# A change to a kernel

A Trainium2 kernel in raw Bass. Each change is traced through the code before it is run; then its result is given, and at the end why.

## The inputs

From the reference program:

~~~python
D_MODEL = 1024
BATCH = 1
SEQ = 512
DEPTH = 2
N_MIXERS = 4
D_FF = 2816
NORM_EPS = 1e-6
N_SUBLAYERS = 3
N_ADA = 3 * N_SUBLAYERS
POOL_WINDOWS = (2, 4, 8, 16)
POOL_GROUP = D_MODEL // len(POOL_WINDOWS)
POOL_MAX_W = max(POOL_WINDOWS)
FOX_HEADS = 16
FOX_HEAD_DIM = D_MODEL // FOX_HEADS
FOX_BLOCK = 128
S5_GROUP = 16
S5_GROUPS = D_MODEL // S5_GROUP
S5_STATE = 64
S5_DT_MIN = 1e-3
S5_DT_MAX = 1e-1
CONV_WIDTH = 3
LAYERS_PER_MIXER = tuple(len(range(m, DEPTH, N_MIXERS)) for m in range(N_MIXERS))
HEAD_DIM = 64
A_HEADS = 8
B_HEADS = 4
DILATED_CONFIGS = ((128, 1), (512, 4), (2048, 16))
MAX_WINDOW = 2048
Q_BLOCK = 128
A_WIDTH = A_HEADS * HEAD_DIM
B_QK_WIDTH = B_HEADS * 2 * HEAD_DIM
B_V_WIDTH = B_HEADS * 2 * HEAD_DIM
ATTN_IN = 3 * A_WIDTH + 2 * B_QK_WIDTH + B_V_WIDTH
ATTN_OUT = A_WIDTH + B_V_WIDTH
ATTN_SPLITS = (A_WIDTH, 2 * A_WIDTH, 3 * A_WIDTH, 3 * A_WIDTH + B_QK_WIDTH, 3 * A_WIDTH + 2 * B_QK_WIDTH)
LRU_WIDTH = D_MODEL
LRU_BLOCKS = 8
def setup_inputs(seed=0):
    out = dict(first_inputs(seed))
    for name, value in second_inputs(seed + 1).items():
        if name != "x":
            out[name + "_2"] = value
    return out
def setup_inputs(seed=0):
    import zlib
    import numpy as np
    out = dict(_drawn_inputs(seed))
    spreads = {}
    factors = {'norm_g': 3.893,
     'pool_scale': 3.228,
     'fox_q_gain': 8.0,
     'fox_k_gain': 8.0,
     'attn_norm_2': 3.626,
     'a_q_norm_2': 32.708,
     'a_k_norm_2': 40.372,
     'b_q_norm_2': 7.292,
     'b_k_norm_2': 7.352,
     'b_sub_norm_2': 157.857,
     'b_lam_q1_2': 32.448,
     'b_lam_k1_2': 200.0,
     'rec_norm_2': 20.439,
     'rec_conv_b_2': 13.783,
     'rec_gate_a_b_2': 58.646,
     'rec_gate_x_b_2': 57.278,
     'ffn_norm_2': 18.45,
     'ffn_conv_b_2': 31.924}
    for name, (base, spread) in spreads.items():
        noise = np.random.default_rng([zlib.crc32(name.encode()), seed]).standard_normal(out[name].shape)
        drawn = base * np.exp(spread * noise) if base else spread * noise
        out[name] = __import__('jax').numpy.asarray(drawn.astype(out[name].dtype))
    for name, factor in factors.items():
        out[name] = (out[name] * factor).astype(out[name].dtype)
    return out
~~~

## The kernel

This version passes the check below. Parts that the changes do not touch are left out, as marked.

~~~python
from contextlib import ExitStack, nullcontext
import numpy as np
import concourse.bass as bass
from concourse import mybir
F32, F32R, BF16, I32 = mybir.dt.float32, mybir.dt.float32r, mybir.dt.bfloat16, mybir.dt.int32
ALU = mybir.AluOpType
ACT = mybir.ActivationFunctionType
S, D, KT = 512, 1024, 8
DFF, FFN2 = 2816, 3072
NSUB = 6
ADA = 3 * D
EPS = 1e-6
RING = 4
HEADS, HD = 16, 64
MASKED = -1e30
RSQRT_SEED = float(0x5F3759DF)
SEG = [0, 128, 384, 768, 1280]
PAIRS = HEADS // 2
# ... lines 19 to 26 stand in the diff
SUM_SLOT, LAST_SLOT = 3, 2
BAND = 144
NBAND = 4 * 2 * BAND
NADA = 24
ADA_RING = 3
LOG1P = [1 / 3, 1 / 5, 1 / 7, 1 / 9, 1 / 11, 1 / 13, 1 / 15]
_COLS = [("adab", NSUB * 24), ("ng", NSUB * KT), ("pscale", KT), ("attn_norm", KT), ("rec_norm", KT),
# ... lines 34 to 94 left out
    for st, after in zip(plan, plan[1:] + [None]):
# ... lines 96 to 99 left out
def build(nc, A, out, upto=None):
    plan, NCH = make_plan(upto)
    ctx = ExitStack()
    with ctx:
# ... lines 104 to 111 left out
        HH = sb("HH", [128, KT, S], F32R)
        HL = sb("HL", [128, KT, S], F32R)
# ... lines 114 to 122 left out
        with ExitStack() as temps:
            WK = sb("WK", [128, 4, S], F32, temps)
# ... lines 125 to 128 left out
        PTS = sb("PTS", [128, 20, 128])
# ... lines 130 to 143 left out
        gains = sb("gains", [128, 8])
# ... lines 145 to 148 left out
        RS = sb("RS", [128, 2, 4])
        pst = sb("pst", [128, 2, 4])
        QB = arena[:, 0:4096].rearrange("p (k t) -> p k t", k=KT)
        KB = arena[:, 4096:8192].rearrange("p (k t) -> p k t", k=KT)
        VB = arena[:, 8192:12288].rearrange("p (k c) -> p k c", k=4)
# ... lines 154 to 159 left out
        OT = accf[:, 5120:6144].rearrange("p (s q w) -> p s q w", s=2, q=4)
        OT_flat = lambda pair: OT[:, pair % 2, :, :].rearrange("p q w -> p (q w)")
        TB = [TBb[:, :], piece[:, 0:1280], TBa[:, 0, :], TBa[:, 1, :]]
        SQ_JUNK = piece[:, 1280:1536].bitcast(BF16).rearrange("p (q w) -> p q w", q=4)
        ZT = arena[:, 0:4096].rearrange("p (a c) -> p a c", a=4)
# ... lines 165 to 179 left out
        PS = [ctx.enter_context(nc.psum_tensor(f"PS{i}", [128, 4, 512], F32)) for i in range(2)]
        def plain(fox, i):
            return fox or i >= COMBINED
        def tile_of(fox, i):
            return i if fox else SECOND[i]
        def before(pair, a, b):
# ... lines 186 to 192 stand in the diff
        raw_full = [sem(f"raw_full{r}") for r in range(RING)]
        ada0_in = [sem(f"ada0_in{i}") for i in range(8)]
        ada_in = [sem(f"ada_in{i}") for i in range(ADA_RING)]
        bias_in = [sem(f"bias_in{i}") for i in range(4)]
        hi_done, lo_done, chunk_used, bank_free = (sem(n) for n in (
            "hi_done", "lo_done", "chunk_used", "bank_free"))
# ... lines 199 to 214 left out
        score_done, s_ready, p_ready, tr_done, pt_act, pt_vec = (sem(n) for n in (
            "score_done", "s_ready", "p_ready", "tr_done", "pt_act", "pt_vec"))
        pv_done, pv_read, sub_normed, o_turned, o_hi, o_ready = (sem(n) for n in (
            "pv_done", "pv_read", "sub_normed", "o_turned", "o_hi", "o_ready"))
        bias_masked, rz_ready, combined, sub_summed, rz_spread, rz_copied = (sem(n) for n in (
            "bias_masked", "rz_ready", "combined", "sub_summed", "rz_spread", "rz_copied"))
        pool_step, sub_root = (sem(n) for n in ("pool_step", "sub_root"))
# ... lines 222 to 243 left out
        def _(sp):
# ... lines 245 to 248 left out
            sp.dma_start(condb, A["params"][0:1, NCOL + NBAND:].broadcast_to((128, D))).then_inc(par_in, 16)
# ... lines 250 to 277 left out
        def _(pl):
# ... lines 279 to 289 left out
            for st in plan:
                if st["kind"] == "attend":
                    if st["fox"]:
                        pl.wait_ge(cum_done, 1)
                        for qt in range(4):
                            pl.dma_start(negcum[:, SEG[qt]:SEG[qt + 1]], HT[0:HEADS, 0, 0:128 * (qt + 1)]).then_inc(cum_out, 16)
# ... lines 296 to 303 left out
                            h, slot = 2 * tile_of(st["fox"], i) + u, 2 * (pair % 2) + u
# ... lines 305 to 341 left out
        def _(act):
# ... lines 343 to 350 left out
            def split_until(n):
                while at["split"] < min(n, NCH):
                    split(at["split"])
                    at["split"] += 1
# ... lines 355 to 386 left out
            def pair_exp(pair, i, rounds):
                n = 0
                for rnd, qts in enumerate(ROUNDS):
                    for u in range(2):
                        for qt in qts:
# ... lines 392 to 399 left out
                            F(seg, seg, ACT.Exp, bias=NM[:, slot, qt:qt + 1], scale=-1.0,
                              accum_out=Z[:, slot, qt:qt + 1]).then_inc(p_ready, 1)
            def hidden_group(st, e, g, c_end, cv, j, dt, it):
# ... lines 403 to 405 left out
                else:
                    for t in range(4):
# ... lines 408 to 413 left out
                        F(WK[:, t, :], PS[g % 2][:, t, :], ACT.Identity, bias=b, scale=w2).then_inc(conv_base, 1)
                    act.wait_ge(bank_free, g + 1 + it * 2)
                    F(SG[:, :, :], WK[:, 0:2, :], ACT.Gelu_apprx_tanh).then_inc(gate_act, 1)
                if st["conv"] is None:
                    act.wait_ge(bank_free, g + 1 + it * 2)
# ... lines 419 to 421 left out
                F(dst, PR[:, :, :], ACT.Copy).then_inc(act_hi, 1)
            for st in plan:
                kind, c, g = st["kind"], st["c"], st["g"]
                if kind == "norm":
# ... lines 426 to 429 left out
                    for i in range(KT):
# ... lines 431 to 433 left out
                        else:
                            act.wait_ge(bank_free, g + 1)
                        if st["s"] is not None:
                            F(HH[:, k, :], HT[:, k % 2, :], ACT.Identity,
                              bias=mod[:, st["s"], k:k + 1]).then_inc(hh_done, 1)
                        else:
                            F(HH[:, k, :], HT[:, k % 2, :], ACT.Copy).then_inc(hh_done, 1)
# ... lines 441 to 465 left out
                elif kind == "poolmix":
                    for part in range(2):
                        act.wait_ge(chunk_used, c + part + 1)
                        F(ZT[:, 0:2, 512 * part:512 * part + 512], PS[(g + part) % 2][:, 0:2, :], ACT.Copy).then_inc(mixed, 1)
# ... lines 470 to 475 left out
                elif kind == "attproj":
                    def square_hi(idx, t):
                        act.wait_ge(qk_square, idx + 1)
                        F(SH[:, t, :], WK[:, t, :], ACT.Copy).then_inc(qk_hi, 1)
                    for i in range(4):
# ... lines 481 to 490 left out
                        for t in range(4):
                            F(dst[:, t, :], PS[g % 2][:, t, :], ACT.Copy).then_inc(act_step, 1)
# ... lines 493 to 498 left out
                        for p in range(2):
                            if p == 0:
                                act.wait_ge(qk_var, q + 1)
                            else:
                                act.wait_ge(bank_free, g + 1)
                            F(PR[:, :, :], SG[:, :, :], ACT.Abs_reciprocal_sqrt).then_inc(qk_root, 1)
                            split_until(c_end + RING + 2 + p)
                            if p == 0 or i == 3:
                                act.wait_ge(qk_done, 2 * q + p + 1)
# ... lines 508 to 514 stand in the diff
                elif kind == "attend":
                    p0, fox = st["a"] // 2, st["fox"]
                    for i in range(PAIRS + 2):
                        if 1 <= i < PAIRS:
                            pair_exp(p0 + i, i, (0,))
                        if 2 <= i <= PAIRS + 1 and plain(fox, i - 2):
                            act.wait_ge(rz_spread, before(p0 + i - 1, 1, 0))
                            if not fox:
                                act.wait_ge(o_turned, min(i - 3, COMBINED))
                            F(OT_flat(p0 + i - 2), attend_bank(7, g), ACT.Copy).then_inc(rz_copied, 1)
                        if 1 <= i < PAIRS:
# ... lines 526 to 532 stand in the diff
                                act.wait_ge(pv_done, b)
                            m = 0
                            for r, (bank, mine) in enumerate(t_rounds(fox, i - 1)):
                                n = min(4, 10 * (1 + plain(fox, i - 1)) - m)
                                if mine:
                                    act.wait_ge(tr_done, before(b, 5, 3) + r + 1)
                                    F(PTS[:, m:m + n, :], attend_bank(bank, g)[:, 0:128 * n], ACT.Copy).then_inc(pt_act, 1)
                                m += n
                        if 1 <= i < PAIRS:
                            pair_exp(p0 + i, i, (2,))
                        if 2 <= i <= PAIRS + 1:
                            b = p0 + i - 2
                            act.wait_ge(pv_read, b + 1)
# ... lines 546 to 551 stand in the diff
                                    F(SQ_JUNK[:, qt, :], OT[:, b % 2, qt, :], ACT.Square, accum_out=SZ[:, b % 2, qt:qt + 1])\
                                        .then_inc(sub_summed, 1)
                elif kind == "rec":
                    c0, g0 = c, g
                    def rec_base(t):
                        col = COL["recconv"] + t * 5
                        F(WK[:, t % 4, :], PS[(g0 + t // 4) % 2][:, t % 4, :], ACT.Identity, bias=par[:, col + 4:col + 5],
                          scale=par[:, col + 3:col + 4]).then_inc(rc_base, 1)
                    def rec_hi(t):
                        act.wait_ge(rc_conv, t + 1)
                        F(AH[:, t, :], WK[:, t % 4, :], ACT.Copy).then_inc(rc_hi, 1)
# ... lines 563 to 577 left out
                    for h in range(2):
                        cg, tiles = c0 + 8 + 5 * h, range(4 * h, 4 * h + 4)
                        for i in range(2):
# ... lines 581 to 591 left out
                            act.wait_ge(bank_free, g)
                            act.sem_inc(bank_free, 1)
                            g += 1
                        split_until(cg + RING + 1)
                        for t in tiles:
                            if h == 1:
                                act.wait_ge(y_done, t - 3)
                            F(lru_t(t), lru_r(t), ACT.Tanh, scale=sp4[:, 7, t:t + 1]).then_inc(tanh_done, 1)
                        split_until(cg + 1 + RING + 1)
                        for t in tiles:
                            act.wait_ge(tanh_done, t + 1)
                            F(lru_r(t), lru_r(t), ACT.Exp, scale=sp4[:, 5, t:t + 1]).then_inc(exp_done, 1)
# ... lines 604 to 609 left out
                        if h == 1:
                            for t in range(4):
                                act.wait_ge(y_done, t + 1)
                                act.wait_ge(y_prod, t + 1)
                                F(HH[:, t, :], gelu_at(0)[:, t, :], ACT.Copy).then_inc(y_hi, 1)
                        F(gelu_at(h), PS[g % 2][:, :, :], ACT.Gelu_apprx_tanh).then_inc(gelu_ready, 1)
                        act.wait_ge(gelu_ready, h + 1)
                        act.sem_inc(bank_free, 1)
                        split_until(cg + 5 + RING)
                        g += 1
                    for t in range(4, KT):
                        act.wait_ge(y_prod, t + 1)
                        F(HH[:, t, :], gelu_at(1)[:, t - 4, :], ACT.Copy).then_inc(y_hi, 1)
                elif kind == "finish":
                    for a in (0, 2):
                        act.wait_ge(xt_done, KT + 2 + a)
                        F(XOUT[:, a, 512:D], PS[(g + 1) % 2][:, a, :], ACT.Copy).then_inc(out_act, 1)
                elif kind == "start":
                    for k in range(KT):
                        act.wait_ge(xt_done, k + 1)
                        F(X[:, k, :], PS[k // 4][:, k % 4, :], ACT.Copy).then_inc(x_ready if k % 4 < 3 else bank_free, 1)
# ... lines 631 to 634 left out
        def _(dve):
            at = dict(split=0, step=0, ada=0)
            TT, TS, STT = nc.vector.tensor_tensor, nc.vector.tensor_scalar, nc.vector.scalar_tensor_tensor
# ... lines 638 to 641 left out
            def split(c, dc=0):
                r = c % RING
                dve.wait_ge(hi_done, dc + (c + 1))
                TT(wl[:, r, :], raw[:, r, :], wh[:, r, :].bitcast(F32), ALU.subtract).then_inc(lo_done, 1)
            def split_until(n):
                while at["split"] < min(n, NCH):
                    split(at["split"])
                    at["split"] += 1
            def rsqrt(y, v, t, last=None):
                link(TS(y.bitcast(I32), v.bitcast(I32), -0.5, RSQRT_SEED, ALU.mult, ALU.add))
                for i in range(3):
                    link(TT(t, v, y, ALU.mult))
                    link(STT(t, t, -0.5, y, ALU.mult, ALU.mult))
# ... lines 655 to 705 left out
            def ada0_done(k, n):
                dve.wait_ge(ada0_step, 2 * (k + n))
                scale = mod[:, 0, 8 + k:8 + k + n]
# ... lines 709 to 759 left out
            def pair_scores(pair, i, fox, g, rounds):
                if 0 in rounds and i >= 2:
                    dve.wait_ge(tr_done, before(pair - 1, 5, 3))
                for rnd, qts in enumerate(ROUNDS):
                    for u in range(2) if rnd in rounds else ():
                        slot = 2 * (pair % 2) + u
                        if rnd == 0 and fox:
                            dve.wait_ge(bias_masked, 2 * pair + u + 1)
                        elif rnd == 0:
                            dve.wait_ge(bias_in[slot], 16 * (4 + i // 2 + 1))
                        dve.wait_ge(score_done, 6 * pair + 2 * rnd + u + 1)
                        for qt in qts:
                            w, o = 128 * (qt + 1), (128 if qt == 2 else 0)
                            nc.vector.tensor_tensor_reduce(
                                SP_[:, slot, SEG[qt]:SEG[qt + 1]], attend_bank(u + 2 * (rnd == 1), g)[:, o:o + w],
                                TB[slot][:, SEG[qt]:SEG[qt + 1]], -1.0, 3e38,
                                ALU.add, ALU.min, NM[:, slot, qt:qt + 1]).then_inc(s_ready, 1)
            def pair_sums(pair, i, fox):
                slot = 2 * (pair % 2)
                dve.wait_ge(p_ready, 8 * pair + 8)
                if plain(fox, i):
                    nc.vector.reciprocal(rz[:, slot:slot + 2, :], Z[:, slot:slot + 2, :]).then_inc(rz_ready, 1)
                    return
                link(nc.vector.reciprocal(rz[:, slot:slot + 2, :], Z[:, slot:slot + 2, :]))
                link(TS(rz[:, slot + 1, :], rz[:, slot + 1, :], lam[:, 5:6], None, ALU.mult))
                TT(rz[:, slot + 1, :], rz[:, slot + 1, :], Z[:, slot, :], ALU.mult).then_inc(rz_ready, 1)
                dve.wait_ge(rz_ready, pair + 1)
                for qt in (3, 2, 1, 0):
                    first, second = (SP_[:, slot + u, SEG[qt]:SEG[qt + 1]] for u in range(2))
                    STT(first, second, rz[:, slot + 1, qt:qt + 1], first, ALU.mult, ALU.add).then_inc(combined, 1)
# ... lines 790 to 813 left out
            for st in plan:
# ... lines 815 to 823 left out
                elif kind == "norm":
# ... lines 825 to 845 left out
                    for k in range(KT):
# ... lines 847 to 849 left out
                        STT(HT[:, k % 2, :], X[:, k, :], gain, ps[:, 2, :], ALU.mult, ALU.mult)\
                            .then_inc(ht_done if k < 7 else bank_free, 1)
# ... lines 852 to 896 left out
                elif kind == "poolmix":
                    gate, nm = mod[:, st["s"], 16:24], st["next"]
                    for part in range(2):
# ... lines 900 to 903 left out
                        dve.sem_inc(bank_free, 1)
                        split_until(c + part + 1 + RING)
                    for k in range(KT):
                        dve.wait_ge(pooled, k + 1)
                        x = X[:, k, :]
                        STT(x, PS[(g + 2 + k // 4) % 2][:, k % 4, :], gate[:, k:k + 1], x, ALU.mult, ALU.add)\
                            .then_inc(x_ready if k % 4 < 3 else bank_free, 1)
# ... lines 911 to 917 left out
                elif kind == "attproj":
                    for i in range(4):
                        c += 4
                        if st["fox"] and i == 0:
# ... lines 922 to 928 left out
                            TT(z, w, mn, ALU.min).then_inc(f_neg, 1)
# ... lines 930 to 934 left out
                            link(STT(p, w, -2.0, m, ALU.mult, ALU.add))
                            nc.vector.tensor_tensor_scan(HT[0:HEADS, 0, :], ones[0:HEADS, 0:1].broadcast_to((HEADS, S)), p,
# ... lines 937 to 940 left out
                        gain = gains[:, attn_scales(st["fox"])[i]:attn_scales(st["fox"])[i] + 1]
                        for t in range(4):
                            dve.wait_ge(qk_hi, 4 * q + t + 1)
                            TT(SL[:, t, :], WK[:, t, :], SH[:, t, :].bitcast(F32), ALU.subtract).then_inc(qk_lo, 1)
                        for p in range(2):
                            dve.wait_ge(qk_stat, 4 * q + 2 * p + 2)
                            TS(SG[:, :, :], PS[g % 2][:, 2 * p:2 * p + 2, :], 1.0 / HD, EPS, ALU.mult, ALU.add)\
                                .then_inc(qk_var if p == 0 else bank_free, 1)
                            dve.wait_ge(qk_root, 2 * q + p + 1)
                            y, t = PR[:, :, :], WK[:, 2 * p:2 * p + 2, :]
                            link(TT(t, SG[:, :, :], y, ALU.mult))
                            link(STT(t, t, -0.5, y, ALU.mult, ALU.mult))
                            link(STT(t, t, 1.5, y, ALU.add, ALU.mult))
                            d = dst[:, 2 * p:2 * p + 2, :]
                            STT(d, d, gain, t, ALU.mult, ALU.mult).then_inc(qk_done, 1)
                            split_until(c + RING + 2 + p)
                        g += 1
                    split_until(c + 4 + RING - 1)
                    dve.wait_ge(chunk_used, c + 4)
# ... lines 960 to 966 stand in the diff
                    dve.sem_inc(bank_free, 1)
                    split_until(c + 8 + RING)
                elif kind == "attend":
# ... lines 970 to 983 stand in the diff
                            dve.wait_ge(pv_done, b + 1)
                            if plain(fox, i - 2):
                                o = OT_flat(b)
                                dve.wait_ge(rz_copied, before(b + 1, 1, 0))
                                TT(o, attend_bank(6, g), o, ALU.mult).then_inc(pv_read, 1)
                            else:
                                if i >= 4:
                                    dve.wait_ge(o_turned, i - 3)
                                TT(OT[:, b % 2, :, :], attend_bank(6, g).rearrange("p (q w) -> p q w", q=4),
                                   rz[:, 2 * (b % 2), :].unsqueeze(2).broadcast_to((128, 4, 128)), ALU.mult)\
# ... lines 994 to 1003 stand in the diff
                            if b >= 1:
                                dve.wait_ge(pv_done, b)
                            m = 0
                            for r, (bank, on_act) in enumerate(t_rounds(fox, i - 1)):
                                n = min(4, 10 * (1 + plain(fox, i - 1)) - m)
                                if not on_act:
                                    dve.wait_ge(tr_done, before(b, 5, 3) + r + 1)
                                    nc.vector.tensor_copy(PTS[:, m:m + n, :], attend_bank(bank, g)[:, 0:128 * n])\
                                        .then_inc(pt_vec, 1)
                                m += n
                        if 2 <= i <= PAIRS + 1 and plain(fox, i - 2):
                            k = tile_of(fox, i - 2)
                            dve.wait_ge(o_hi, p0 + FINISHED[fox][i - 2])
                            TT(HL[:, k, :], OT_flat(p0 + i - 2), HH[:, k, :].bitcast(F32), ALU.subtract)\
                                .then_inc(o_ready if i - 2 < KT - 1 else bank_free, 1)
                elif kind == "rec":
                    c0 = c
                    def y_lo(tiles):
                        for t in tiles:
                            dve.wait_ge(y_hi, t + 1)
                            TT(HL[:, t, :], gelu_at(t // 4)[:, t % 4, :], HH[:, t, :].bitcast(F32), ALU.subtract)\
                                .then_inc(o_ready, 1)
                    def rec_tap(t, tap):
# ... lines 1027 to 1032 left out
                        STT(y, PS[(g0 + t // 4) % 2][:, t % 4, 0:S - sh], par[:, col:col + 1], y, ALU.mult, ALU.add)\
                            .then_inc(rc_tap if tap else rc_conv, 1)
                    def rec_lo(t):
                        dve.wait_ge(rc_hi, t + 1)
                        TT(AL[:, t, :], WK[:, t % 4, :], AH[:, t, :].bitcast(F32), ALU.subtract).then_inc(rc_ready, 1)
# ... lines 1038 to 1043 left out
                    dve.sem_inc(bank_free, 1)
# ... lines 1045 to 1053 left out
                    dve.sem_inc(bank_free, 1)
                    rec_lo(KT - 1)
                    for h in range(2):
                        cg = c0 + 8 + 5 * h
                        split_until(cg + 1 + RING)
                        for t in range(4 * h, 4 * h + 5):
                            if t < 4 * h + 4:
# ... lines 1061 to 1064 left out
                                STT(lru_a(t), lru_r(t), 1.0, lru_t(t), ALU.add, ALU.mult).then_inc(t_read, 1)
                                dve.wait_ge(t_read, t + 1)
                                link(TS(lru_a(t), lru_a(t), -1.0, 1.0, ALU.mult, ALU.add))
                            if t > 4 * h:
                                u = t - 1
                                dve.wait_ge(root_done, u + 1)
                                link(STT(lru_r(u), lru_r(u), 1.0, lru_t(u), ALU.add, ALU.mult))
                                dve.wait_ge(ix_done, 2 * u + 2)
                                link(TT(lru_r(u), lru_r(u), lru_i(u), ALU.mult))
# ... lines 1074 to 1081 left out
                        for t in range(4):
# ... lines 1083 to 1085 left out
                            TT(gel, lru_i(4 * h + t), gel, ALU.mult).then_inc(y_prod, 1)
# ... lines 1087 to 1094 left out
        def _(pe):
            MM = nc.tensor.matmul
            def unit(c, half, g, operands, first, last, dc=0, swap=False, lo_after=None, signal=None):
# ... lines 1098 to 1102 left out
                if lo_after:
# ... lines 1104 to 1107 left out
                    for j in range(4):
                        mm = MM(PS[g % 2][:, j, :], weights(wh, j), operands(j)[1], start=False, stop=last)
                else:
                    for j in range(4):
# ... lines 1112 to 1117 left out
                        for i, (l, x) in enumerate(trio):
                            mm = MM(PS[g % 2][:, j, :], l, x, start=(first and i == 0), stop=(last and i == 2))
                if half == 1:
                    mm.then_inc(chunk_used, 1)
                elif signal:
                    mm.then_inc(signal, 1)
            def group(c, g, n, tiles, ready=None, inserts=None, dc=0, dg=0, swap=False, skip_after=99):
                if g >= 2:
                    pe.wait_ge(bank_free, dg + (g - 1))
# ... lines 1127 to 1137 left out
            def keep_busy(g, n):
                for _ in range(n):
                    MM(PS[g % 2][:, 3, :], identb[:, :], maskb[:, :].unsqueeze(1).broadcast_to((128, 4, 128)),
                       start=True, stop=True, skip_group_check=True)
            def square_sums(nm, slot):
# ... lines 1143 to 1146 left out
                for a in range(4):
                    mm = MM(PS[nm["g"] % 2][:, 0, a:a + 1], WK[:, slot, 128 * a:128 * a + 128], ones[:, 0:1],
                            start=(slot == SUM_SLOT and a == 0), stop=(slot == LAST_SLOT), skip_group_check=True)
                if slot == LAST_SLOT:
                    mm.then_inc(sq_used, 1)
            def turn_back(g, half):
                pe.wait_ge(bank_free, g - 1 + half)
                for a in range(4):
                    for k in range(4):
                        mm = nc.tensor.transpose(PS[(g + half) % 2][:, a, 128 * k:128 * k + 128],
                                                 X[:, 4 * half + k, 128 * a:128 * a + 128], ident[:, :])
                    if half or a == 3:
                        mm.then_inc(xt_done, 1)
            def tilewise(st, c, g, nt, operand, ready=None):
                nm = st["next"]
                pe.wait_ge(bank_free, g - 1)
                for b in range(4 * nt):
# ... lines 1164 to 1166 left out
                    if nm and b == (2 * nt if nt > 2 else 4 * nt - 1):
                        pe.wait_ge(bank_free, nm["g"] - 1)
# ... lines 1169 to 1176 left out
                    for i, (l, x) in enumerate(((wh[:, r, w], xh), (wh[:, r, w], xl), (wl[:, r, w], xh))):
                        mm = MM(PS[g % 2][:, j, :], l, x, start=(k == 0 and i == 0), stop=(k == nt - 1 and i == 2))
                    if b % 8 == 7:
                        mm.then_inc(chunk_used, 1)
                if nm and nt == 2:
                    square_sums(nm, SUM_SLOT)
            def score_mms(pair, k, g, rounds):
                for rnd, qts in enumerate(ROUNDS):
                    for qt in qts if rnd in rounds else ():
                        w, o = 128 * (qt + 1), (128 if qt == 2 else 0)
                        for u in range(2):
                            rows = slice(64 * u, 64 * u + 64)
                            mm = MM(attend_bank(u + 2 * (rnd == 1), g)[:, o:o + w], QB[rows, k, 128 * qt:128 * qt + 128],
                                    KB[rows, k, 0:w], start=True, stop=True, skip_group_check=True)
                            if qt == qts[-1]:
                                mm.then_inc(score_done, 1)
            def value_mms(pair, i, fox, g):
                bank, slot, col = attend_bank(6, g), 2 * (pair % 2), 128 * tile_of(fox, i)
# ... lines 1195 to 1200 stand in the diff
                                    rz[:, slot + u, qt:qt + 1].broadcast_to((128, 64)), ident[:, :],
                                    start=True, stop=True, skip_group_check=True)
                    mm.then_inc(rz_spread, 1)
                pe.wait_ge(pt_vec, before(pair + 1, 3, 1))
                if plain(fox, i):
                    for kt in range(4):
                        for u in range(2):
                            at_, n = 10 * u + KT_AT[kt], 4 - kt
                            mm = MM(bank[64 * u:64 * u + 64, 128 * kt:512], VB[:, kt, col + 64 * u:col + 64 * u + 64],
                               PTS[:, at_:at_ + n, :].rearrange("p n q -> p (n q)"), start=(kt == 0), stop=(kt == 3),
                               skip_group_check=True)
                else:
                    for qt in range(4):
                        for kt in range(qt + 1):
                            mm = MM(bank[:, 128 * qt:128 * qt + 128], PTS[:, KT_AT[kt] + qt - kt, :], VB[:, kt, col:col + 128],
                                    start=(kt == 0), stop=(kt == qt), skip_group_check=True)
                mm.then_inc(pv_done, 1)
            def transposes(pair, i, fox, g):
                if plain(fox, i):
                    pe.wait_ge(p_ready, 8 * pair + 8)
                    blocks = [(u, kt, qt) for u in range(2) for kt, qt in BLOCKS]
                else:
# ... lines 1223 to 1234 stand in the diff
                                                 ident[:, :])
# ... lines 1236 to 1247 stand in the diff
                return HH[:, k, :], HL[:, k, :]
            def a_tile(k, j):
                return AH[:, k, :], AL[:, k, :]
            pe.wait_ge(par_in, 80)
            pe.wait_ge(const_done, 4)
            for st in plan:
                kind, c, g, n = st["kind"], st["c"], st["g"], st["n"]
                h_ready_at = lambda k: [(h_ready, 8 * n - 8 + k + 1)]
                if kind == "start":
                    pe.wait_ge(x_in, 16)
                    for k in range(KT):
                        for a in range(4):
                            mm = nc.tensor.transpose(PS[k // 4][:, k % 4, 128 * a:128 * a + 128],
                                                     XIN[:, a, 128 * k:128 * k + 128], ident[:, :])
                        mm.then_inc(xt_done, 1)
                elif kind == "norm":
                    ps, s = PS[g % 2], st["s"]
                    if s == 0:
                        pe.wait_ge(bank_free, g)
# ... lines 1267 to 1271 left out
                    for a in range(4):
                        mm = MM(ps[:, 2, 128 * a:128 * a + 128], st4[:, 1, a:a + 1].broadcast_to((128, 128)), ident[:, :],
                                start=True, stop=True)
                    mm.then_inc(rb_ready, 1)
# ... lines 1276 to 1296 left out
                elif kind == "poolmix":
                    nm = st["next"]
                    for part in range(2):
                        pe.wait_ge(bank_free, g + part - 1)
                        pe.wait_ge(lo_done, c + part + 1)
                        r, ps = (c + part) % RING, PS[(g + part) % 2]
                        for kk in range(4):
                            k, w = 4 * part + kk, slice(256 * kk, 256 * kk + 256)
                            pe.wait_ge(h_ready, 8 * n - 8 + k + 1)
                            for a in range(4):
                                o, t = ps[:, a, 256 * (kk // 2):256 * (kk // 2) + 256], slice(128 * a, 128 * a + 128)
                                for i, (l, x) in enumerate(((HH[:, k, t], wh[:, r, w]), (HH[:, k, t], wl[:, r, w]),
                                                            (HL[:, k, t], wh[:, r, w]))):
                                    mm = MM(o, l, x, start=(kk == 0 and i == 0), stop=(kk == 3 and i == 2),
                                            skip_group_check=True)
                        mm.then_inc(chunk_used, 1)
                    pe.wait_ge(bands_in, 16)
                    for d in range(KT):
# ... lines 1315 to 1317 left out
                        if d == 7:
                            pe.wait_ge(bank_free, nm["g"] - 1)
                        for b in range(4):
                            n_, o = (BAND if b < 3 else 128), (d // 2 * 2 + (b > 0)) * BAND
                            mm = MM(PS[(g + 2 + half) % 2][:, j, 128 * b:128 * b + n_], ZT[:, b, 128 * d:128 * d + 128],
                                    bands[:, o:o + n_], start=(b == 0), stop=(b == 3), skip_group_check=True)
                        mm.then_inc(pooled, 1)
                    square_sums(nm, SUM_SLOT)
                elif kind == "attproj":
# ... lines 1327 to 1334 left out
                    def forget(c=c, g=g):
                        pe.wait_ge(bank_free, g)
# ... lines 1337 to 1339 left out
                        for k in range(KT):
                            w = slice(128 * k, 128 * k + 128)
                            for i, (l, x) in enumerate(((wh[:, r, w], HH[:, k, :]), (wh[:, r, w], HL[:, k, :]),
                                                        (wl[:, r, w], HH[:, k, :]))):
                                mm = MM(PS[(g + 1) % 2][:, 0, :], l, x, start=(k == 0 and i == 0), stop=(k == KT - 1 and i == 2))
                        mm.then_inc(chunk_used, 1)
                    inserts = None
                    for i in range(6):
# ... lines 1348 to 1355 left out
                        else:
                            if i == 5:
                                def first_scores(g=g, q=st["q"], pair=st["a"] // 2, k=tile_of(st["fox"], 0)):
                                    pe.wait_ge(bank_free, g)
                                    pe.wait_ge(qk_done, 2 * q + 8)
                                    score_mms(pair, k, g + 1, (0, 1))
                                def last_scores(g=g, pair=st["a"] // 2, k=tile_of(st["fox"], 0)):
                                    pe.wait_ge(s_ready, 8 * pair + 4)
                                    score_mms(pair, k, g + 1, (2,))
                                inserts = {2: first_scores, 6: last_scores}
                            group(c, g, KT, lambda k, j: (HH[:, k, 128 * j:128 * j + 128], HL[:, k, 128 * j:128 * j + 128]),
                                  None, inserts, swap=True)
                            inserts = None
# ... lines 1369 to 1375 stand in the diff
                            score_mms(p0 + i, tile_of(fox, i), g, (0, 1))
                        if i >= 2:
                            value_mms(p0 + i - 2, i - 2, fox, g)
# ... lines 1379 to 1384 stand in the diff
                            turn_pair(p0 + i - 3, i - 3, fox, g)
                elif kind == "project":
                    if st["src"] == "attend":
                        ga = g - 1
                        attended = plan[plan.index(st) - 1]
                        pe.wait_ge(pv_read, attended["a"] // 2 + PAIRS)
                        order = range(KT) if attended["fox"] else SECOND
                        def ready(k):
                            if k == KT - 1:
                                return [(bank_free, ga + 1)]
                            return [(o_ready, st["o"] - (KT - 1) + max(k + 1, KT - 2))]
                    else:
                        order = range(KT)
                        def ready(k):
                            return [(o_ready, st["o"] - KT + k + 1)]
                    group(c, g, KT, lambda k, j: h_tile(order[k], j), ready)
                    tilewise(st, c + 4, g + 1, KT, lambda j, k: (HH[:, k, :], HL[:, k, :]))
                elif kind == "rec":
                    group(c, g, KT, h_tile, h_ready_at)
                    tilewise(st, c + 4, g + 1, KT, lambda j, k: (HH[:, k, :], HL[:, k, :]))
                    c, g = c + 8, g + 2
                    for h in range(2):
                        for i in range(2):
                            pe.wait_ge(bank_free, g - 1)
# ... lines 1409 to 1416 left out
def _pack(inp):
# ... lines 1418 to 1464 left out
    project(f["attn_w_out_2"][0], SECOND)
# ... lines 1466 to 1530 left out
        for qt in range(4):
# ... lines 1532 to 1547 left out
~~~

## The check

Each version is built for the chip and then run in the instruction-level simulator with its race detector on. The run must end, and the outputs must be finite and agree with the reference within bounds. A version can fail by a data race, a semaphore race, a deadlock, NaN or inf, wrong values, a read of memory that it has not written, or a refusal by the build. The simulator fills memory that was never written with NaN and refuses most reads of bytes that still belong to an earlier tile.

## Change 1, to the kernel above

~~~diff
--- before.py
+++ after.py
@@ -19,8 +19,10 @@
 ROUNDS = ((0, 2), (3,), (1,))
 BLOCKS = [(kt, qt) for kt in range(4) for qt in range(kt, 4)]
 KT_AT = (0, 4, 7, 9)
-T_PLAIN = ((4, True), (5, False), (6, False), (7, True), (4, False))
-T_COMBINED = ((4, True), (5, True), (6, False))
+T_FIRST = ((4, True), (5, False), (6, False), (7, True), (4, False))
+T_PLAIN = ((4, True), (6, False), (7, False), (4, True), (6, False))
+T_COMBINED = ((4, True), (7, True), (6, False))
+TURN_BANK = 5
 SECOND = (4, 5, 6, 7, 0, 1, 2, 3)
 COMBINED = 4
 FINISHED = {True: (1, 2, 3, 4, 5, 6, 7, 8), False: (1, 2, 3, 5, 4, 6, 7, 8)}
@@ -186,7 +188,7 @@
             n = min(max(pair - PAIRS, 0), COMBINED)
             return a * (pair - n) + b * n
         def t_rounds(fox, i):
-            return T_PLAIN if plain(fox, i) else T_COMBINED
+            return T_FIRST if fox else T_PLAIN if plain(fox, i) else T_COMBINED
         def attend_bank(b, g):
             return PS[(g + b // 4) % 2][:, b % 4, :]
         negcum = nc.dram_tensor("negcum", (HEADS, SEG[4]), F32, kind="Internal").ap()
@@ -508,7 +510,6 @@
                         c, g = c_end, g + 1
                     split_until(c + 4 + RING)
                     pair_exp(st["a"] // 2, 0, (0, 1, 2))
-                    split_until(c + 8 + RING - 1)
                     act.wait_ge(chunk_used, c + 8)
                     F(VB[:, 2:4, 512:1024], PS[(g + 1) % 2][:, 2:4, :], ACT.Copy).then_inc(v_half, 1)
                     split_until(c + 8 + RING)
@@ -526,7 +527,7 @@
                             pair_exp(p0 + i, i, (1,))
                         if 4 <= i < 4 + COMBINED and not fox:
                             act.wait_ge(o_turned, i - 4 + 1)
-                            F(HH[:, SECOND[i - 4], :], attend_bank(5, g), ACT.Copy, scale=gains[:, 6:7]).then_inc(o_hi, 1)
+                            F(HH[:, SECOND[i - 4], :], attend_bank(TURN_BANK, g), ACT.Copy, scale=gains[:, 6:7]).then_inc(o_hi, 1)
                         if 1 <= i <= PAIRS:
                             b = p0 + i - 1
                             if b >= 1:
@@ -546,6 +547,8 @@
                             if plain(fox, i - 2):
                                 F(HH[:, tile_of(fox, i - 2), :], OT_flat(b), ACT.Copy).then_inc(o_hi, 1)
                             else:
+                                if i >= 3:
+                                    act.wait_ge(sub_summed, 4 * (i - 2))
                                 if i >= 4:
                                     act.wait_ge(sub_root, i - 3)
                                 for qt in range(4):
@@ -960,7 +963,6 @@
                     nc.vector.tensor_copy(VB[:, :, 0:512], PS[g % 2][:, :, :]).then_inc(bank_free, 1)
                     split_until(c + 4 + RING)
                     pair_scores(st["a"] // 2, 0, st["fox"], g + 2, (0, 1, 2))
-                    split_until(c + 8 + RING - 1)
                     dve.wait_ge(chunk_used, c + 8)
                     nc.vector.tensor_copy(VB[:, 0:2, 512:1024], PS[(g + 1) % 2][:, 0:2, :]).then_inc(v_half, 1)
                     dve.wait_ge(v_half, 2 if st["fox"] else 4)
@@ -970,14 +972,12 @@
                     p0, fox = st["a"] // 2, st["fox"]
                     for i in range(PAIRS + 2):
                         if 1 <= i < PAIRS:
-                            pair_scores(p0 + i, i, fox, g, (0, 1))
-                        if 3 <= i and not plain(fox, i - 3):
-                            b = p0 + i - 3
-                            ot = OT[:, b % 2, :, :]
-                            dve.wait_ge(sub_root, i - 3 + 1)
-                            TT(ot, ot, RS[:, b % 2, :].unsqueeze(2).broadcast_to((128, 4, 128)), ALU.mult)\
-                                .then_inc(sub_normed, 1)
-                        if 1 <= i <= PAIRS:
+                            pair_scores(p0 + i, i, fox, g, (0,))
+                        if 1 <= i <= PAIRS and not plain(fox, i - 1):
+                            pair_sums(p0 + i - 1, i - 1, fox)
+                        if 1 <= i < PAIRS:
+                            pair_scores(p0 + i, i, fox, g, (1,))
+                        if 1 <= i <= PAIRS and plain(fox, i - 1):
                             pair_sums(p0 + i - 1, i - 1, fox)
                         if 2 <= i <= PAIRS + 1:
                             b = p0 + i - 2
@@ -994,10 +994,16 @@
                                     .then_inc(pv_read, 1)
                         if 1 <= i < PAIRS:
                             pair_scores(p0 + i, i, fox, g, (2,))
+                        if 3 <= i and not plain(fox, i - 3):
+                            b = p0 + i - 3
+                            ot = OT[:, b % 2, :, :]
+                            dve.wait_ge(sub_root, i - 3 + 1)
+                            TT(ot, ot, RS[:, b % 2, :].unsqueeze(2).broadcast_to((128, 4, 128)), ALU.mult)\
+                                .then_inc(sub_normed, 1)
                         if 4 <= i < 4 + COMBINED and not fox:
                             k = SECOND[i - 4]
                             dve.wait_ge(o_hi, p0 + FINISHED[fox][i - 4])
-                            STT(HL[:, k, :], attend_bank(5, g), gains[:, 6:7], HH[:, k, :].bitcast(F32),
+                            STT(HL[:, k, :], attend_bank(TURN_BANK, g), gains[:, 6:7], HH[:, k, :].bitcast(F32),
                                 ALU.mult, ALU.subtract).then_inc(o_ready, 1)
                         if 1 <= i <= PAIRS:
                             b = p0 + i - 1
@@ -1195,6 +1201,8 @@
                 pe.wait_ge(pt_act, before(pair + 1, 2, 2))
                 if plain(fox, i):
                     pe.wait_ge(rz_ready, pair + 1)
+                    if not fox:
+                        pe.wait_ge(pt_vec, before(pair, 3, 1) + 2)
                     for qt in range(4):
                         for u in range(2):
                             mm = MM(attend_bank(7, g)[64 * u:64 * u + 64, 128 * qt:128 * qt + 128],
@@ -1223,12 +1231,14 @@
                     pe.wait_ge(combined, 4 * (i + 1))
                     blocks = [(0, kt, qt) for kt, qt in BLOCKS]
                 for r, (bank, _) in enumerate(t_rounds(fox, i)):
-                    if r == 1 and not fox and 3 <= i < 3 + COMBINED:
-                        pe.wait_ge(o_ready, KT - 1 + FINISHED[fox][i - 3])
-                    if r == 2 and pair >= 1:
+                    if bank == 6 and r < 3 and pair >= 1:
                         pe.wait_ge(pv_read, pair)
-                    if r == 4:
+                    if r == 4 and fox:
                         pe.wait_ge(pt_act, before(pair, 2, 2) + 1)
+                    if r == 3 and not fox:
+                        pe.wait_ge(pt_act, before(pair, 2, 2) + 1)
+                    if r == 4 and not fox:
+                        pe.wait_ge(pt_vec, before(pair, 3, 1) + 1)
                     for m, (u, kt, qt) in enumerate(blocks[4 * r:4 * r + 4]):
                         mm = nc.tensor.transpose(attend_bank(bank, g)[:, 128 * m:128 * m + 128],
                                                  SP_[:, 2 * (pair % 2) + u, SEG[qt] + 128 * kt:SEG[qt] + 128 * kt + 128],
@@ -1236,12 +1246,10 @@
                     mm.then_inc(tr_done, 1)
             def turn_pair(pair, i, fox, g):
                 pe.wait_ge(sub_normed, i + 1)
-                if plain(fox, i + 2):
-                    pe.wait_ge(pt_vec, before(pair + 2, 3, 1) + 1)
-                else:
-                    pe.wait_ge(pt_act, before(pair + 2, 2, 2) + 2)
+                if i:
+                    pe.wait_ge(o_ready, KT - 1 + FINISHED[fox][i - 1])
                 for qt in range(4):
-                    mm = nc.tensor.transpose(attend_bank(5, g)[:, 128 * qt:128 * qt + 128],
+                    mm = nc.tensor.transpose(attend_bank(TURN_BANK, g)[:, 128 * qt:128 * qt + 128],
                                              OT[:, pair % 2, qt, :], ident[:, :])
                 mm.then_inc(o_turned, 1)
             def h_tile(k, j):
@@ -1369,7 +1377,6 @@
                         c, g = c + 4 + with_forget, g + 1
                 elif kind == "attend":
                     p0, fox = st["a"] // 2, st["fox"]
-                    pe.wait_ge(bank_free, g)
                     for i in range(PAIRS + 2):
                         if 1 <= i < PAIRS:
                             pe.wait_ge(s_ready, 8 * (p0 + i))
@@ -1379,6 +1386,8 @@
                         if 1 <= i < PAIRS:
                             pe.wait_ge(s_ready, 8 * (p0 + i) + 4)
                             score_mms(p0 + i, tile_of(fox, i), g, (2,))
+                        if i == 1:
+                            pe.wait_ge(bank_free, g)
                         if 1 <= i <= PAIRS:
                             transposes(p0 + i - 1, i - 1, fox, g)
                         if i >= 3 and not plain(fox, i - 3):
~~~

### Trace

1. Hunks in order.
 - Tables: fox keeps its old list as `T_FIRST`. The second attend gets `T_PLAIN` on banks 4,6,7,4,6 and `T_COMBINED` on 4,7,6; `TURN_BANK = 5`. `t_rounds` selects among them.
 - ACT and DVE in attproj: `split_until(c + 8 + RING - 1)` goes.
 - ACT attend: o_hi reads `TURN_BANK`; a `sub_summed` wait is added before the squares.
 - DVE attend: `pair_scores` rounds 0 and 1 are split, with combined `pair_sums` between them; the `sub_normed` multiply moves after round 2; o_lo reads `TURN_BANK`.
 - PE: a `pt_vec` wait before the bank-7 spread; new waits in `transposes`; `turn_pair` now waits `o_ready`; `bank_free` moves from the top of attend to i = 1, before the transposes.

2. Round counts. `before(pair, 2, 2)` and `before(pair, 3, 1)` assume ACT 2 and DVE 3 per plain pair, and ACT 2 and DVE 1 per combined pair. New `T_PLAIN` has True at r = 0, 3 and False at 1, 2, 4. `T_COMBINED` has two True and one False. The totals of 5 and 3 rounds match `before(b, 5, 3)`, and the copy loops use the same table, so the `m` offsets into PTS still run 0,4,8,12,16 and 0,4,8.

3. Removed splits. Can `chunk_used, c + 8` starve? The V groups use chunks c..c+7. The preceding `split_until(c + 4 + RING)` with RING = 4 splits through c+7 on both engines. PE's last scores need `s_ready, 8 * pair + 4`, which DVE supplies in `pair_scores` before its `chunk_used` wait. The later `split_until(c + 8 + RING)` restores the lookahead. No starvation.

4. Moved `bank_free`. Attend's g is one past the second V group, so banks 0-3 (`PS[g % 2]`) held the first V half and banks 4-7 the second. At i = 1 `score_mms` writes only banks 0-3: bank = `u + 2 * (rnd == 1)`. Those were freed for `first_scores` by its own `bank_free` wait, and `s_ready, 8 * (p0 + 1)` shows pair 0's reads finished. `value_mms` starts at i = 2. The first write to banks 4-7 is `transposes` at i = 1, behind `if i == 1: pe.wait_ge(bank_free, g)`. DVE issues that increment after `v_half` and before attend, independent of the new scores. Safe.

5. Bank 4. Round 0 of idx b reuses bank 4 from idx b-1. PE has already run `value_mms` of b-1, which waits for all of that pair's `pt_act` and `pt_vec`. In the new plain list round 3 rewrites bank 4 after `before(pair, 2, 2) + 1`, which is ACT's read of round 0. For fox, r = 4 keeps that same wait.

6. Bank 6. PV output sits there until DVE's `pv_read`. Plain round 1, combined round 2 and fox round 2 all satisfy `bank == 6 and r < 3` and wait `pv_read, pair`. Plain round 4 rewrites bank 6 after `before(pair, 3, 1) + 1`, DVE's copy of round 1. `value_mms` writes it only after the full `pt_vec` count.

7. Bank 7. Combined round 1 is read by ACT; the next pair's `value_mms` waits the whole `pt_act`, so idx 4's round 2 may overwrite it. For plain idx 4 (pair 12), DVE reads round 2 as its second copy, and the spread waits `before(12, 3, 1) + 2`. That closes the write against the DVE read, where `pt_act` alone no longer would. Then idx 5's round 2 follows the spread that ACT copies out: is that copy finished? Round 1 waited `pv_read, 13`; DVE's plain product for pair 12 waited on `rz_copied` before producing it. Closed. Fox round 3 gets the same protection from its round-2 wait, and its round 3 is on ACT, covered by `pt_act`.

8. Bank 5 in the second attend. No round uses it now. `turn_pair` of idx 0 follows `bank_free`. For idx 1 it waits `o_ready` 7 + 1 = 8: fox contributes seven, the eighth being idx 0's STT. At idx 3 it waits 7 + `FINISHED[2]` = 10. That STT itself waits for `o_hi`, so ACT's read is also over. Afterwards project's first write to these banks needs six of the seven `o_ready` (`max(k + 1, KT - 2)`); idx 3's STT is fifth by `FINISHED`. The banks are free.

9. Could that wait deadlock? PE trip i runs scores, value(i-2), scores round 2, transposes(i-1), turn(i-3). Take i = 5. Turn(2) needs DVE's STT for idx 1 in trip 5. That needs ACT's o_hi for idx 1 (`o_turned` 2, from PE trip 4) and the multiply for idx 2 (`sub_root` 3, from ACT's squares in trip 4). DVE's PV of idx 3 needs value(3), earlier in PE trip 5. Transposes of idx 4 at round 4 need DVE's round-1 copy, which follows those two operations; none waits for PE's turn(2). No cycle.

10. The DVE reorder. At trip i combined `pair_sums(i-1)` waits `p_ready` through ACT's `pair_exp` round 2 of trip i-1. That depends on PE transposes(i-2), which need `combined` from DVE trip i-1 and `pv_read` from that trip. All are earlier than the new wait. PE's round-0 and round-1 scores for idx i do not depend on DVE's round 1 of idx i. `s_ready` still counts four, two, two. `pair_sums` writes rz in slot (i-1)%2 while PV(i-2) reads the other.

11. OT and SQ_JUNK. PV at trip i writes the slot of idx i-4 after `o_turned, i - 3`; the multiply for that idx was in trip i-1, then PE turned it. The multiply at trip i touches idx i-3, the slot opposite PV(i-2). RS for idx i-1, same slot as idx i-3, follows squares that need PV(i-1), which waited `o_turned, i - 2`; so the old RS read is complete. The producer of `sub_root` is in left-out lines; its counts are unchanged.

12. Did the old order protect SQ_JUNK? At i = 3 the old multiply waited `sub_root, 1` before PV(1), which ordered idx 0's squares before idx 1's. With the multiply later that chain is gone, but the new `sub_summed, 4 * (i - 2)` gives 4 at i = 3, 8 at i = 4 and 12 at i = 5: exactly the increments of earlier idx. ACT has already issued them, so it cannot hang.

13. Plain OT slots. ACT's spread copy at i = 6 waits `o_turned` 3 (idx 2, same slot); at i = 7 it waits 4, given by PE trip 6. DVE's multiply at i = 6 for idx 3 waits `sub_root` 4 from trip-5 squares. Last trips 8 and 9 have only plain work, without turns. Operands stay legal: DVE's STT on bank 5 has one PSUM tensor, and ACT and DVE write SBUF.

14. Weighing. Every moved or relaxed order has a replacement. The riskiest access is plain pair 12's spread into bank 7 while DVE may still read a transpose there; `pe.wait_ge(pt_vec, before(pair, 3, 1) + 2)` closes it. Remaining doubt is in left-out GpSimd lines. The forecast is a pass.

Verdict before the run: it passes the check (chance of passing: 86 in 100).

### Result

The version passed the check. It also gave the right result on a Trainium2 chip.

## Why change 1 passed

A near version failed with a data race:

~~~text
PsumBankConflict: PSUM bank conflict (core 0): PE WRITE(PS1) and the earlier DVE READ(PS1) both use PSUM bank 7, partitions 0-31, and nothing orders them: the earlier instruction is DVE instruction #1478 and engine PE is only synchronized with DVE instructions through #1477.
Prior Instruction I-6639 : DVE TensorCopy wait:S[tr_done]>=55 out=[dt.float32@PTS_set+1024:[[2560, 128], [1, 512]]] in=[dt.float32@PS1_set+1536:[[2048, 128], [1, 512]]]  update:S[pt_vec]++1
[cut]
~~~

From that version to this one:

~~~diff
--- before.py
+++ after.py
@@ -1202,4 +1202,6 @@
                 if plain(fox, i):
                     pe.wait_ge(rz_ready, pair + 1)
+                    if not fox:
+                        pe.wait_ge(pt_vec, before(pair, 3, 1) + 2)
                     for qt in range(4):
                         for u in range(2):
~~~

The easiest place to break is bank 7 in the second attend. The new `T_PLAIN` lists `(7, False)` as round 2, so DVE copies that bank out. In `T_FIRST`, which fox keeps, bank 7 is `(7, True)`, an ACT copy, so `pe.wait_ge(pt_act, before(pair + 1, 2, 2))` covers it before the spread writes `attend_bank(7, g)`.

For a plain pair of the second attend, `rz_ready` does not help, because DVE issues `pair_sums` ahead of its copies. `transposes` waits only for `before(pair, 3, 1) + 1`, the round-1 copy. The full `pt_vec` wait stands after the spread.

The message fits pair 12. Fox gives 8 × 5 = 40 rounds and the combined pairs 4 × 3 = 12, so `S[tr_done]>=55` is round 2; `PTS_set+1024` is m = 8, and `PS1_set+1536` is bank 7. The message leaves the PE write unnamed; by the printed code it is the spread in pair 12's `value_mms`, PE's first write to bank 7 after that round's transposes. The added wait asks for 3 × 8 + 4 + 2 = 30, exactly that copy.

The deciding rule, from the message, is that PE and DVE accesses to one bank and the same partitions must be ordered. The Trainium skill's PSUM page also calls such a collision a hardware error.

The trace in hindsight. The forecast was right. Step 7 decided it: it named pair 12's spread against DVE's copy and closed it with the `before(12, 3, 1) + 2` wait, the line the near version lacks.

One statement in step 7 is false: "the next pair's `value_mms` waits the whole `pt_act`". For combined idx 3 the wait is in that pair's own `value_mms`: pair 11 waits for `before(12, 2, 2)` = 24, and it runs before idx 4's transposes. The conclusion stands.

Steps 11 and 14 rest partly on left-out lines, the `sub_root` producer and GpSimd. The result settles both for this build and these inputs.

To carry over. When a table moves a PSUM bank's evacuation from ACT to DVE, check that the next PE write to that bank is ordered after that very copy, for example by a wait on the new reader's semaphore with a count that includes it, and that the wait stands before the write and not after it.
